# A change to a kernel

A Trainium2 kernel in raw Bass. Each change is traced through the code before it is run; then its result is given, and at the end why.

## The inputs

From the reference program:

~~~python
D_MODEL = 2048
BATCH = 1
SEQ = 256
DEPTH = 1
DEC_BATCH = 8
DEC_SEQ = 8
PAST_LEN = 256
PAGE_SIZE = 128
HEAD_DIM = 128
NSA_HEADS = 8
NSA_KV_HEADS = 2
NSA_GROUP = NSA_HEADS // NSA_KV_HEADS
CMP_LEN = 32
CMP_STRIDE = 16
SEL_BLOCK = 64
SEL_TOP_N = 16
WINDOW = 512
FORCE_BONUS = 1.0e4
MOBA_HEADS = 4
MOBA_BLOCK = 256
MOBA_TOP_K = 3
MEM_HEADS = 4
N_MEM = 256
NSA_Q_BLOCK = 64
MOBA_Q_BLOCK = 32
NSA_WIDTH = NSA_HEADS * HEAD_DIM
NSA_KV_WIDTH = NSA_KV_HEADS * HEAD_DIM
MOBA_WIDTH = MOBA_HEADS * HEAD_DIM
MEM_WIDTH = MEM_HEADS * HEAD_DIM
N_BRANCH = 3
IN_SPLITS = (NSA_WIDTH, 2 * NSA_KV_WIDTH, 2 * NSA_KV_WIDTH, 2 * NSA_KV_WIDTH, 3 * NSA_HEADS, NSA_WIDTH,
             MOBA_WIDTH, 2 * MOBA_WIDTH, MOBA_WIDTH, MEM_WIDTH, MEM_WIDTH, N_BRANCH * D_MODEL)
IN_WIDTH = sum(IN_SPLITS)
RMS_EPS = 1e-6
NEG_INF = -1e30
kernel_name = 'hybrid_nsa_moba_memory_step'
_drawn_inputs = setup_inputs
def setup_inputs(seed: int = 0) -> dict:
    key = jax.random.key(seed)
    ks = jax.random.split(key, 24)
    f32 = jnp.float32
    n_pages = PAST_LEN // PAGE_SIZE
    n_pool = (5 * DEC_BATCH * n_pages + 3) // 4
    win_rows = min(WINDOW, PAST_LEN)
    def nrm(k, shape, scale):
        return jax.random.normal(k, shape, f32) * scale
    page_table = jax.random.permutation(ks[0], n_pool)[:DEC_BATCH * n_pages].reshape(DEC_BATCH, n_pages).astype(jnp.int32)
    return {
        'x_prompt': nrm(ks[1], (BATCH, SEQ, D_MODEL), 1.0),
        'x_sample': nrm(ks[2], (DEC_BATCH, DEC_SEQ, D_MODEL), 1.0),
        'cache_cmp_kv': nrm(ks[3], (DEPTH, n_pool, PAGE_SIZE, 2, NSA_KV_HEADS, HEAD_DIM), 1.0),
        'cache_sel_kv': nrm(ks[4], (DEPTH, n_pool, PAGE_SIZE, 2, NSA_KV_HEADS, HEAD_DIM), 1.0),
        'cache_moba_kv': nrm(ks[5], (DEPTH, n_pool, PAGE_SIZE, 2, MOBA_HEADS, HEAD_DIM), 1.0),
        'cache_win_kv': nrm(ks[6], (DEPTH, DEC_BATCH, win_rows, 2, NSA_KV_HEADS, HEAD_DIM), 1.0),
        'cache_mem_kv': nrm(ks[7], (DEPTH, DEC_BATCH, N_MEM, 2, MEM_HEADS, HEAD_DIM), 1.0),
        'page_table': page_table,
        'mem_prompt': nrm(ks[8], (BATCH, N_MEM, D_MODEL), 1.0),
        'norm_g': 1.0 + nrm(ks[9], (DEPTH, D_MODEL), 0.1),
        'w_in': nrm(ks[10], (DEPTH, D_MODEL, IN_WIDTH), D_MODEL ** -0.5),
        'phi_pos': nrm(ks[11], (DEPTH, 2, CMP_LEN, HEAD_DIM), 0.1),
        'phi_w1': nrm(ks[12], (DEPTH, 2, CMP_LEN, HEAD_DIM, HEAD_DIM), (CMP_LEN * HEAD_DIM) ** -0.5),
        'phi_w2': nrm(ks[13], (DEPTH, 2, HEAD_DIM, HEAD_DIM), HEAD_DIM ** -0.5),
        'mem_norm_g': 1.0 + nrm(ks[14], (DEPTH, D_MODEL), 0.1),
        'w_mem_kv': nrm(ks[15], (DEPTH, D_MODEL, 2 * MEM_WIDTH), D_MODEL ** -0.5),
        'w_br_nsa': nrm(ks[16], (DEPTH, NSA_WIDTH, D_MODEL), NSA_WIDTH ** -0.5),
        'w_br_moba': nrm(ks[17], (DEPTH, MOBA_WIDTH, D_MODEL), MOBA_WIDTH ** -0.5),
        'w_br_mem': nrm(ks[18], (DEPTH, MEM_WIDTH, D_MODEL), MEM_WIDTH ** -0.5),
        'w_out': nrm(ks[19], (DEPTH, D_MODEL, D_MODEL), D_MODEL ** -0.5),
        'final_norm_g': 1.0 + nrm(ks[20], (D_MODEL,), 0.1),
    }
def setup_inputs(seed=0):
    import zlib
    import numpy as np
    out = dict(_drawn_inputs(seed))
    spreads = {}
    factors = {'phi_pos': 5.805}
    for name, (base, spread) in spreads.items():
        noise = np.random.default_rng([zlib.crc32(name.encode()), seed]).standard_normal(out[name].shape)
        drawn = base * np.exp(spread * noise) if base else spread * noise
        out[name] = jnp.asarray(drawn.astype(out[name].dtype))
    for name, factor in factors.items():
        out[name] = (out[name] * factor).astype(out[name].dtype)
    return out
~~~

## The kernel

This version passes the check below. Parts that the changes do not touch are left out, as marked.

~~~python
import numpy as np
import concourse.bass as bass
from concourse import mybir
from contextlib import ExitStack
P = 128
D_MODEL, SEQ, DEC_BATCH, DEC_SEQ, PAST, PAGE = 2048, 256, 8, 8, 256, 128
HD, NSA_H, GROUPS, MOBA_H, MEM_H, N_MEM = 128, 8, 2, 4, 4, 256
REP = NSA_H // GROUPS
CMP_LEN, CMP_STRIDE = 32, 16
N_CMP = SEQ // CMP_STRIDE - 1
EPS = 1e-6
NEG = -1e30
KB = D_MODEL // P
# ... lines 14 to 17 left out
KEYS_S = PAST + DEC_SEQ
SEQS = DEC_BATCH + 1
SCALE = HD ** -0.5
W_CMP, W_SEL, W_WIN, W_GN = 1024, 1536, 2048, 2560
W_ZN, W_QB, W_KB, W_ZB, W_QM, W_ZM, W_GM = 2584, 3608, 4120, 5144, 5656, 6168, 6680
NG = 3 * NSA_H
J_K, J_MEM, J_CMP, J_Q, J_PHI, J_V, J_Z, J_G0, J_MRG, J_OUT, J_END = 0, 4, 8, 10, 16, 20, 24, 32, 40, 64, 72
# ... lines 25 to 31 stand in the diff
i32 = mybir.dt.int32
ALU = mybir.AluOpType
ACT = mybir.ActivationFunctionType
AX = mybir.AxisListType.X
class Chain:
    def __init__(self, eng, sem):
        self.eng, self.sem, self.n, self.reg, self.per, self.at = eng, sem, 0, None, 0, 0
# ... lines 39 to 44 left out
    def add(self, ins):
# ... lines 46 to 50 left out
    def link(self, ins):
        self.wait(self.add(ins))
    def settle(self):
        self.n, self.at = self.n + self.at, 0
def build(nc, A):
    ctx = ExitStack()
    with ctx:
# ... lines 58 to 67 left out
        def fixed(name, shape, dt=f32):
            t = at(name, shape, dt, top[0])
            top[0] += -(-4 * int(np.prod(shape[1:])) // 32) * 32
            return t
# ... lines 72 to 76 left out
        ident = fixed("ident", [P, P])
        ones = fixed("ones", [P, P])
# ... lines 79 to 89 left out
        st = fixed("st", [P, 16])
# ... lines 91 to 173 left out
        bt = fixed("bt", [P, 3, TOK])
        top[0] = Z_
        y_t = fixed("y_t", [P, KB, TOK])
        y_out = fixed("y_out", [P, 2, KB, HALF])
        y_sq = fixed("y_sq", [P, 2, TOK])
        y_ss = fixed("y_ss", [P, TOK])
# ... lines 180 to 185 stand in the diff
        vnew_dram = nc.dram_tensor("vnew_scratch", [N_SMP, 8 * P], f32, kind="Internal").ap()
        def two(name):
            return [sem(f"{name}{u}") for u in range(2)]
        raw_ready, hi_ready, lo_ready, mm_done, w_free = [two(n) for n in ("raw_ready", "hi_ready", "lo_ready", "mm_done", "w_free")]
        v_out, g12_rdy = two("v_out"), two("g12_rdy")
        m_in, raw1_in = [[sem(f"{name}{n}") for n in range(4)] for name in ("m_in", "raw1_in")]
# ... lines 192 to 194 left out
        (gains_in, ones_rdy, wg0_rdy, hi1_rdy, lo1_rdy, x_squared, m_squared, x_summed, m_summed, ss_done, rms_v, rms_r, hi_x, lo_x, hi_m, lo_m, gn_in, gn_rdy, gn_done, gn_copied,
         consts_in, g_turned, g_tanh, g_rows, pages_in, cmp_in, cmp_in2, c_hi_rdy, c_lo_rdy, c_half, mem_back, pos_in, own_cmp, hid_x, hid_e, hid_rdy, kc_done,
         kc_rdy, im_v, im_r, im_rdy, v_turned, v_rows_rdy, kv_out, gate_wr, gate_rd, vnew_wr, win_wr) = [sem(n) for n in (
             "gains_in ones_rdy wg0_rdy hi1_rdy lo1_rdy x_squared m_squared x_summed m_summed ss_done rms_v rms_r hi_x lo_x hi_m lo_m gn_in gn_rdy gn_done gn_copied "
             "consts_in g_turned g_tanh g_rows pages_in cmp_in cmp_in2 c_hi_rdy c_lo_rdy c_half mem_back pos_in own_cmp hid_x hid_e hid_rdy kc_done "
             "kc_rdy im_v im_r im_rdy v_turned v_rows_rdy kv_out gate_wr gate_rd vnew_wr win_wr").split()]
        (s_ready, vc_rdy, max_rdy, exp_done, p_ready, pt_ready, pt_copied, o_ready, o_copied, z_rdy, z_tanh, z_done, g0_rdy,
         smp_saved, pt_win_copied) = [sem(n) for n in ("s_ready vc_rdy max_rdy exp_done p_ready pt_ready pt_copied o_ready "
                                        "o_copied z_rdy z_tanh z_done g0_rdy smp_saved pt_win_copied").split()]
        (b_staged, kt_in, vs_in, bs_ready, bvc_rdy, bmax_rdy, bexp_done, bp_ready, bpt_ready, bpt_copied, brow_ready,
# ... lines 205 to 213 stand in the diff
        def one(t, idx, n=TOK, first=0):
            return t[:, bass.ds(idx, 1), first:first + n].rearrange("p a c -> p (a c)")
        def positions(half):
            return slice(0, CMP_STRIDE) if half is None else slice(half * CMP_STRIDE // 2, (half + 1) * CMP_STRIDE // 2)
        def raw_blocks(c, q0, q1, half):
            return cmp_t[:, c, q0:q1, :].rearrange("p q (g s n) -> p (q g) s n", g=PAGES, s=CMP_STRIDE)[:, :, positions(half), :]
# ... lines 220 to 233 left out
        def _(sp):
            def weight_tile(u, j):
                sp.wait_ge(lo_ready[u], j + 1)
                sp.dma_start(raw[:, u, :, :].rearrange("p k c -> p (k c)"),
                             A["stream"][bass.ds(j * 2 + u, 1), :, :].rearrange("a p c -> p (a c)")
                             ).then_inc(raw_ready[u], 16)
            def weight_tiles(j0, j1):
                with sp.Fori(j0, j1) as j:
                    for u in range(2):
                        weight_tile(u, j)
            def memory_rows(n):
                sp.dma_start(m_t[:, 4 * n:4 * n + 4, :], A["m_t"][:, 4 * n:4 * n + 4, :]).then_inc(m_in[n], 16)
            def page_of(b, n):
                return sp.value_load(pages[0:1, b * PAGES + n:b * PAGES + n + 1], min_val=0, max_val=A["n_pool"] - 1)
            def compression_page(b, n):
                page = page_of(b, n)
                for c in range(2):
                    sp.dma_start(cmp_t[:, c, 2 * b:2 * b + 2, n * PAGE:(n + 1) * PAGE],
                                 A["cmp_pages"][bass.ds(page, 1), c, :, :, :].rearrange("a p g r -> p (a g) r")).then_inc(cmp_in if b < FIRST_SEQS else cmp_in2, 16)
            for u in range(2):
                sp.sem_inc(raw_ready[u], 16)
            for n, (k0, k1) in enumerate(HEAD):
                sp.dma_start(raw[:, 0, k0:k1, :].rearrange("p k c -> p (k c)"), A["stream"][0, :, k0 * P:k1 * P]).then_inc(raw0_in[n], 16)
                if n:
                    sp.dma_start(x_t[:, (k0 + k1) // 2:k1, :], A["x_t"][:, (k0 + k1) // 2:k1, :]).then_inc(x_in[n], 16)
            for n in range(4):
                sp.dma_start(raw[:, 1, 4 * n:4 * n + 4, :].rearrange("p k c -> p (k c)"),
                             A["stream"][1, :, 4 * n * P:(4 * n + 4) * P]).then_inc(raw1_in[n], 16)
            sp.wait_ge(mm_done[0], 2)
# ... lines 263 to 268 left out
            for u in range(2):
                sp.wait_ge(mm_done[u], J_MEM + 5)
            sp.wait_ge(pages_in, 16)
# ... lines 272 to 277 left out
            sp.wait_ge(lo_ready[1], J_V + 1)
            for n in range(4):
                sp.dma_start(raw[:, 1, 4 * n:4 * n + 4, :].rearrange("p k c -> p (k c)"),
                             A["stream"][2 * J_V + 1, :, 4 * n * P:(4 * n + 4) * P]).then_inc(v_raw_in[n], 16)
            sp.sem_inc(raw_ready[1], 16)
            weight_tiles(J_V + 1, J_Z + 1)
            weight_tile(0, J_Z + 1)
            def load_keys(b):
                for n in range(PAGES):
                    page = page_of(b, n)
                    sp.dma_start(kt_nsa[:, 0:2, n * PAGE:(n + 1) * PAGE],
                                 A["sel_k"][bass.ds(page, 1)].rearrange("a p g r -> p (a g) r")).then_inc(kt_in, 16)
                    sp.dma_start(kt_moba[:, :, n * PAGE:(n + 1) * PAGE],
                                 A["moba_k"][bass.ds(page, 1)].rearrange("a p g r -> p (a g) r")).then_inc(kt_in, 16)
                sp.dma_start(kt_nsa[:, 2:4, 0:PAST], A["win_k"][b]).then_inc(kt_in, 16)
                sp.dma_start(kt_mem[:], A["mem_k"][b]).then_inc(kt_in, 16)
            def load_values(b):
                for n in range(PAGES):
                    page = page_of(b, n)
                    sp.dma_start(vs_sel[:, n, :], A["sel_v"][bass.ds(page, 1)].rearrange("a p c -> p (a c)")).then_inc(vs_in, 16)
                    sp.dma_start(vs_moba[:, n, :], A["moba_v"][bass.ds(page, 1)].rearrange("a p c -> p (a c)")).then_inc(vs_in, 16)
                sp.dma_start(vs_win[:], A["win_v"][b].rearrange("n p c -> p n c")).then_inc(vs_in, 16)
                sp.dma_start(vs_mem[:], A["mem_v"][b].rearrange("n p c -> p n c")).then_inc(vs_in, 16)
                sp.dma_start(vs_new[0:DEC_SEQ, :], vnew_dram[b * DEC_SEQ:(b + 1) * DEC_SEQ, :]).then_inc(vs_in, 16)
            for i in range(NSA_H):
                weight_tile(1, J_Z + i + 1)
                if i == NSA_H - 1:
                    sp.wait_ge(o_ready, NSA_H)
                    sp.wait_ge(vnew_wr, 16)
                    sp.wait_ge(new_zero, 1)
                    load_values(0)
                weight_tile(0, J_Z + i + 2)
                if i == NSA_H - 2:
                    sp.wait_ge(s_ready, 3 * NSA_H)
                    sp.wait_ge(kv_out, 32)
                    sp.wait_ge(smp_saved, 2)
                    load_keys(0)
                if i == NSA_H - 1:
                    sp.wait_ge(bs_ready, 3)
                    load_keys(1)
            for b in range(DEC_BATCH):
                weight_tile(1, J_G0 + b + 1)
                if b + 1 < DEC_BATCH:
                    sp.wait_ge(brow_ready, b + 1)
                    load_values(b + 1)
                weight_tile(0, J_G0 + b + 2)
                if b + 2 < DEC_BATCH:
                    sp.wait_ge(bs_ready, 3 * (b + 2))
# ... lines 326 to 335 stand in the diff
                pool.sem_inc(v_out[u], 16)
            pool.wait_ge(x_in[3], 32)
            pool.dma_start(w_gn[:], A["w_gn"]).then_inc(gn_in, 16)
            pool.dma_start(fold[:], A["fold"]).then_inc(gn_in, 16)
            pool.wait_ge(mm_done[1], 4)
            pool.dma_start(pages[:], A["page_table"]).then_inc(pages_in, 16)
            for dst, name in ((w_phi2, "phi_w2"), (dist, "dist"), (mask_cmp, "mask_cmp"),
                              (vis_cmp, "vis_cmp"), (slopes, "slopes"), (ident, "ident")):
                pool.dma_start(dst[:], A[name]).then_inc(consts_in, 16)
# ... lines 345 to 359 left out
            pool.dma_start(cmp_t[:, :, 2 * SEQS, :], A["phi_pos"]).then_inc(pos_in, 16)
            for u in range(2):
                pool.wait_ge(w_free[u], J_CMP + 2 + 1)
            pool.dma_start(A["mem_out"][0:4].rearrange("t p c -> p t c"), kv_t[:, 12:16, 0:N_MEM]).then_inc(kv_out, 16)
            pool.dma_start(A["kv_out"][0:12].rearrange("t p c -> p t c"), kv_t[:, 0:12, :]).then_inc(kv_out, 16)
# ... lines 365 to 376 left out
            for dst, name in ((bias_nsa, "bias_nsa"), (bias_moba, "bias_moba")):
                pool.dma_start(dst[:], A[name]).then_inc(bias_in, 16)
# ... lines 379 to 391 left out
            for n in range(DEC_BATCH):
                pool.wait_ge(mm_done[1], J_MRG + 2 * n + 2)
                pool.dma_start(A["win_old"][n], A["cache_win"][n]).then_inc(win_wr, 16)
            for u in range(2):
                pool.wait_ge(mm_done[u], J_OUT + 1)
            pool.dma_start(y_t[:], A["x_t"]).then_inc(y_in, 16)
            pool.wait_ge(mrg_rdy, KB)
            nc.gpsimd.memset(y_ss[:], 0.0).then_inc(y_sums, 1)
            with pool.Fori(0, KB // 2 - 1) as k:
                for u in range(2):
                    pool.wait_ge(w_free[u], k + (J_OUT + 2))
# ... lines 403 to 408 stand in the diff
                pool.wait_ge(v_out[u], 16 * 7)
        @block.scalar
        def _(act):
            def split_hi(u, j):
                act.wait_ge(raw_ready[u], j * 16 + 16)
                act.wait_ge(mm_done[u], j + 1)
                nc.scalar.activation(w_hi[:, u], raw[:, u], ACT.Copy).then_inc(hi_ready[u], 1)
            act.sem_inc(v_rows_rdy, 2)
            act.dma_start(gains[:], A["gains"]).then_inc(gains_in, 16)
            for n, (k0, k1) in enumerate(HEAD):
                last = (k0 + k1) // 2 if n else k1
                act.dma_start(x_t[:, k0:last, :], A["x_t"][:, k0:last, :]).then_inc(x_in[n], 16)
            act.sem_inc(x_in[0], 16)
            def high_part(hi, x, gain, k0, k1, done):
                for kb in range(k0, k1):
                    nc.scalar.activation(hi[:, kb, :], x[:, kb, :], ACT.Identity, scale=gains[:, gain, kb:kb + 1]).then_inc(done, 1)
# ... lines 425 to 427 left out
            nc.scalar.activation(st[:, 15:16], ones[:, 0:1], ACT.Identity)
            act.wait_ge(gains_in, 16)
            def first_high(n):
                act.wait_ge(raw1_in[n], 16)
                nc.scalar.activation(w_hi[:, 1, 4 * n:4 * n + 4], raw[:, 1, 4 * n:4 * n + 4], ACT.Copy).then_inc(hi1_rdy, 1)
            for n, (k0, k1) in enumerate(HEAD):
                act.wait_ge(x_in[n], 32)
                high_part(h_hi, x_t, 0, k0, k1, hi_x)
# ... lines 436 to 456 left out
            nc.scalar.activation(inv[:], rt[:, 0, :], ACT.Sqrt).then_inc(rms_r, 1)
# ... lines 458 to 463 left out
            nc.scalar.activation(inv_m[:], rt[:, 0, 0:N_MEM], ACT.Sqrt).then_inc(rms_r, 1)
            act.wait_ge(im_v, 1)
            nc.scalar.activation(st[:, 10:12], st[:, 8:10], ACT.Sqrt).then_inc(im_r, 1)
            act.wait_ge(g_turned, 1)
            nc.scalar.activation(gate_rows[:], P0[:, 0:384].rearrange("p (n c) -> p n c", c=P)[:, :, 0:NG],
                                 ACT.Tanh, scale=0.5).then_inc(g_tanh, 1)
            def turned_v(u, n, idx, m, new):
# ... lines 471 to 474 left out
                nc.scalar.activation(v_rows[:, :, bass.ds(idx * P, P)],
                                     tb[:, 0:256].rearrange("p (n d) -> p n d", n=2), ACT.Copy).then_inc(v_rows_rdy, 1)
                act.dma_start(A["kv_out"][bass.ds(m + 12, 1)].rearrange("a p c -> p (a c)"), v_tmp[:, u, :]).then_inc(v_out[u], 16)
# ... lines 478 to 486 left out
            for n in range(2):
                nc.scalar.activation(mem_rows[:, n, :], (S2, OB)[n][:], ACT.Copy, scale=st[:, 10 + n:11 + n]).then_inc(v_rows_rdy, 2)
            act.wait_ge(v_rows_rdy, 2 + 4)
            for n in range(2):
                act.dma_start(A["memv_out"][n * P:(n + 1) * P], mem_rows[:, n, :]).then_inc(v_out[n], 16)
# ... lines 492 to 495 left out
            def cmp_high(c, q0, q1, half=None):
                src, dst = raw_blocks(c, q0, q1, half), high_blocks(q0, q1, half)
                nc.scalar.activation(dst, src, ACT.Copy).then_inc(c_hi_rdy, 1)
# ... lines 499 to 508 left out
            def hidden_tanh(c):
                act.wait_ge(hid_x, c + 1)
                nc.scalar.activation(he[:, c, 0:270], hx[:, c, 0:270], ACT.Tanh, scale=0.5).then_inc(hid_e, 1)
# ... lines 512 to 524 left out
            for n in range(4):
                act.wait_ge(v_raw_in[n], 16)
                nc.scalar.activation(w_hi[:, 1, 4 * n:4 * n + 4], raw[:, 1, 4 * n:4 * n + 4], ACT.Copy).then_inc(v_hi_rdy, 1)
# ... lines 528 to 533 left out
            def softmax_rows(p, n, bias):
                nc.scalar.activation(p, p, ACT.Exp, bias=bias, accum_out=sums[:, n:n + 1]).then_inc(exp_done, 1)
# ... lines 536 to 550 left out
            def sample_exps(b):
                act.wait_ge(bmax_rdy, b * 3 + 1)
                nc.scalar.activation(pb_nsa[:, 0:KEYS_S], pb_nsa[:, 0:KEYS_S], ACT.Exp, bias=nmx[:, 0:1], accum_out=sums[:, 0:1]).then_inc(bexp_done, 1)
# ... lines 554 to 556 left out
                nc.scalar.activation(pb_moba[:, 0:KEYS_S], pb_moba[:, 0:KEYS_S], ACT.Exp, bias=nmx[:, 2:3], accum_out=sums[:, 2:3]).then_inc(bexp_done, 1)
                act.wait_ge(bmax_rdy, b * 3 + 3)
                nc.scalar.activation(pb_mem[:], S2[:, 0:N_MEM], ACT.Exp, bias=nmx[:, 3:4], accum_out=sums[:, 3:4]).then_inc(bexp_done, 1)
            def z_tanh_tile(u, i):
# ... lines 561 to 564 left out
                nc.scalar.activation(z_tmp[:], z_t[:, i * 2 + u, :], ACT.Tanh, scale=0.5).then_inc(z_tanh, 1)
# ... lines 566 to 569 left out
            for i in range(NSA_H):
                act.wait_ge(pt_ready, i * 3 + 2)
                nc.scalar.activation(pt_ab[:, 1, :], P1[:], ACT.Copy).then_inc(pt_win_copied, 1)
                z_tanh_tile(0, i)
                act.wait_ge(o_ready, i + 1)
                nc.scalar.activation(o_t[:, i, 0:SEQ], OB[:, 0:SEQ], ACT.Copy)
                nc.scalar.activation(o_t[:, i + NSA_H, 0:SEQ], OB[:, SEQ:2 * SEQ], ACT.Copy).then_inc(o_copied, 1)
# ... lines 577 to 581 left out
            def gate0_tile(u, b):
                split_hi(u, b + (J_G0 + 1))
                act.wait_ge(w_free[u], b + (J_G0 + 2))
                nc.scalar.activation(g0_t[:, b * 2 + u, :], g0_t[:, b * 2 + u, :], ACT.Tanh, scale=0.5).then_inc(g0_rdy, 1)
            for b in range(DEC_BATCH):
# ... lines 587 to 590 left out
                nc.scalar.activation(o_win[:], OB[:, 64:P], ACT.Copy).then_inc(bo_copied, 1)
                nc.scalar.activation(o_t[:, NSA_H:HEADS, SEQ + b * DEC_SEQ:SEQ + (b + 1) * DEC_SEQ],
                                     OB[:, P:3 * P].rearrange("p (h t) -> p h t", t=32)[:, :, 0:DEC_SEQ], ACT.Copy).then_inc(bo_copied, 1)
                gate0_tile(1, b)
            def oz_high(h0, h1):
                for h in range(h0, h1):
                    act.wait_ge(oz_rdy, h + 1)
                    nc.scalar.activation(oz_hi[:, h, :], oz[:, h % 2, :], ACT.Copy).then_inc(oz_hi_rdy, 1)
            oz_high(0, 4)
            for k in range(KB // 2):
                for br in range(2):
                    for u in range(2):
                        split_hi(u, k * 3 + (J_MRG + br + 1))
                        act.wait_ge(w_free[u], k * 3 + (J_MRG + br + 2))
                        nc.scalar.activation(g12[:, u, br, :], g12[:, u, br, :], ACT.Tanh, scale=0.5).then_inc(g12_rdy[u], 1)
                        if k == 0 and br * 2 + u < 3:
                            oz_high(4 + 4 * (br * 2 + u), 8 + 4 * (br * 2 + u))
                for u in range(2):
                    split_hi(u, k * 3 + (J_MRG + 3))
                    act.wait_ge(mrg_rdy, k * 2 + u + 1)
                    nc.scalar.activation(mrg_hi[:, k * 2 + u, :], bt[:, 0, :], ACT.Copy).then_inc(mrg_hi_rdy, 1)
            def gained_block(kb):
                act.wait_ge(w_free[kb % 2], kb // 2 + (J_OUT + 2))
                nc.scalar.activation(y_out[:, :, kb, :], y_t[:, kb, :].rearrange("p (h c) -> p h c", h=2), ACT.Copy,
                                     scale=gains[:, 2, kb:kb + 1]).then_inc(y_gained, 1)
            def gained_half(u, h):
                kb = KB - 2 + u
                act.wait_ge(y_put, 2 * h + u + 1)
                nc.scalar.activation(y_out[:, h, kb, :], y_t[:, kb, h * HALF:(h + 1) * HALF], ACT.Copy, scale=gains[:, 2, kb:kb + 1]).then_inc(y_gained, 1)
            def squared_half(h):
                act.wait_ge(y_put, 2 * h + 1)
                nc.scalar.activation(y_last[:, 2 * h, :], y_t[:, KB - 2, h * HALF:(h + 1) * HALF], ACT.Square).then_inc(y_squared, 1)
            nc.scalar.activation(st[:, 14:15], ones[:, 0:1], ACT.Sqrt)
            for k in range(KB // 2 - 1):
                for u in range(2):
                    split_hi(u, k + (J_OUT + 1))
                    if k:
# ... lines 628 to 639 stand in the diff
            def split_lo(u, j):
                dve.wait_ge(hi_ready[u], j + 1)
                nc.vector.tensor_tensor(w_lo[:, u], raw[:, u], w_hi[:, u].bitcast(f32), ALU.subtract).then_inc(lo_ready[u], 1)
            for u in range(2):
                dve.sem_inc(lo_ready[u], 1)
                dve.sem_inc(w_free[u], 1)
            dve.sem_inc(hi_ready[0], 1)
            dve.sem_inc(lo_ready[0], 1)
            dve.sem_inc(mrg_lo_rdy, 1)
            nc.vector.memset(ones[:], 1.0).then_inc(ones_rdy, 1)
            def root_input(n, total, v_sem):
                nc.vector.tensor_scalar(rt[:, 0, 0:n], total, 1.0 / D_MODEL, EPS, ALU.mult, ALU.add).then_inc(v_sem, 1)
            def inverse_root(n, out, r_sem, count):
                v, t, y = rt[:, 0, 0:n], rt[:, 1, 0:n], out[:, 0:n]
                dve.wait_ge(r_sem, count)
                ch.link(nc.vector.reciprocal(y, y))
                ch.link(nc.vector.tensor_tensor(t, y, y, ALU.mult))
                ch.link(nc.vector.tensor_tensor(t, t, v, ALU.mult))
                ch.link(nc.vector.tensor_scalar(t, t, -0.5, 1.5, ALU.mult, ALU.add))
                ch.link(nc.vector.tensor_tensor(y, y, t, ALU.mult))
            def low_part(lo, x, hi, gain, k0, k1, ready, done):
                for kb in range(k0, k1):
                    dve.wait_ge(ready, kb + 1)
# ... lines 663 to 667 left out
            def gained(w, kbs, width):
                g = gains[:, 0, kbs].unsqueeze(2).to_broadcast([P, kbs.stop - kbs.start, width])
# ... lines 670 to 674 left out
            def add_quarter(sq, n, squared, summed):
                dve.wait_ge(squared, n + 1)
                nc.vector.tensor_tensor(sq[:, 0:4], sq[:, 0:4], sq[:, 4 * n:4 * n + 4], ALU.add).then_inc(summed, 1)
                dve.wait_ge(summed, n)
            def add_last(sq, total, summed):
                nc.vector.tensor_tensor(sq[:, 0:2], sq[:, 0:2], sq[:, 2:4], ALU.add).then_inc(summed, 1)
                dve.wait_ge(summed, 4)
                nc.vector.tensor_tensor(total, sq[:, 0, :], sq[:, 1, :], ALU.add).then_inc(summed, 1)
# ... lines 683 to 723 left out
            nc.vector.tensor_tensor(v_tmp[:, 0, :], P0[:, 0:TOK], inv[:], ALU.mult).then_inc(gn_copied, 1)
# ... lines 725 to 736 left out
            nc.vector.tensor_scalar(st[:, 8:10], P1[:, N_MEM:N_MEM + 2], 1.0 / D_MODEL, EPS, ALU.mult, ALU.add).then_inc(im_v, 1)
# ... lines 738 to 744 left out
            nc.vector.scalar_tensor_tensor(y, t, 1.5, y, ALU.add, ALU.mult).then_inc(im_rdy, 1)
            ch.settle()
            dve.wait_ge(g_tanh, 1)
            nc.vector.tensor_scalar(gate_rows[:], gate_rows[:], 0.5, 0.5, ALU.mult, ALU.add).then_inc(g_rows, 1)
# ... lines 749 to 752 left out
            for k in range(2):
                for u in range(2):
                    dve.wait_ge(mm_done[u], J_MEM + 2 + k)
                    nc.vector.tensor_tensor(kv_t[:, 12 + 2 * k + u, 0:N_MEM], ((S0, S1), W)[k][u][:, 0:N_MEM], inv_m[:], ALU.mult).then_inc(w_free[u], 1)
                    split_lo(u, J_MEM + 1 + k)
            def value_tile(u, j, m, n, scale):
                dve.wait_ge(mm_done[u], j + 2)
                dve.wait_ge(v_out[u], m * 16 + 16)
                nc.vector.tensor_tensor(v_tmp[:, u, 0:n], W[u][:, 0:n], scale[:, 0:n], ALU.mult).then_inc(w_free[u], 1)
# ... lines 762 to 776 left out
            def query_tile(u, j, slot):
                dve.wait_ge(mm_done[u], j + 2)
                nc.vector.scalar_tensor_tensor(slot, W[u][:, 0:TOK], SCALE, inv[:], ALU.mult, ALU.mult).then_inc(w_free[u], 1)
# ... lines 780 to 793 left out
            def hidden_in(c):
# ... lines 795 to 799 left out
                nc.vector.scalar_tensor_tensor(rows, second[:, 0:288].rearrange("p (q n) -> p q n", n=CMP_STRIDE)[:, :, 1:CMP_STRIDE],
                                               st[:, c:c + 1], rows, ALU.add, ALU.add).then_inc(hid_x, 1)
# ... lines 802 to 835 left out
            def prompt_softmax(i):
# ... lines 837 to 849 left out
                if i % REP == 0:
                    nc.vector.tensor_copy(vc_g[0:N_CMP, :], S1[0:N_CMP, 384:512]).then_inc(vc_rdy, 1)
# ... lines 852 to 877 left out
            def sample_softmax(b):
# ... lines 879 to 882 left out
                nc.vector.tensor_scalar_mul(nmx[:, 0:1], st[:, 2:3], -1.0).then_inc(bmax_rdy, 1)
# ... lines 884 to 886 left out
                nc.vector.tensor_scalar_mul(nmx[:, 2:3], st[:, 3:4], -1.0).then_inc(bmax_rdy, 1)
# ... lines 888 to 922 left out
            def z_gated(u, i):
                slot = z_t[:, i * 2 + u, :]
                dve.wait_ge(z_tanh, i * 2 + (u + 1))
                nc.vector.scalar_tensor_tensor(slot, z_tmp[:], 1.0, slot, ALU.add, ALU.mult).then_inc(z_done, 1)
            for i in range(NSA_H):
                dve.wait_ge(pt_ready, i * 3 + 1)
                nc.vector.tensor_copy(pt_ab[:, 0, :], P0[:]).then_inc(pt_copied, 1)
# ... lines 930 to 945 left out
            def gate0_scaled(u, b):
                dve.wait_ge(mm_done[u], b + (J_G0 + 2))
                nc.vector.tensor_tensor(g0_t[:, b * 2 + u, :], W[u][:, 0:TOK], inv[:], ALU.mult).then_inc(w_free[u], 1)
            dve.wait_ge(z_done, HEADS)
            for b in range(DEC_BATCH):
                dve.wait_ge(bpt_ready, b * 3 + 1)
                nc.vector.tensor_copy(ptb[0][:].rearrange("p n c -> p (n c)"), P0[:, 0:384]).then_inc(bpt_copied, 1)
                dve.wait_ge(bpt_ready, b * 3 + 2)
                nc.vector.tensor_copy(ptb[1][:].rearrange("p n c -> p (n c)"), P1[:, 0:384]).then_inc(bpt_copied, 1)
# ... lines 955 to 964 left out
                nc.vector.tensor_tensor(o_t[:, 0:NSA_H, SEQ + b * DEC_SEQ:SEQ + (b + 1) * DEC_SEQ],
                                        OB[:, 0:64].rearrange("p (h t) -> p h t", t=DEC_SEQ),
                                        o_win[:].rearrange("p (h t) -> p h t", t=DEC_SEQ), ALU.add).then_inc(bo_copied, 1)
                gate0_scaled(1, b)
                split_lo(1, b + (J_G0 + 1))
            def oz_split(h0, h1):
                for h in range(h0, h1, 2):
                    for u in range(2):
                        if h:
                            dve.wait_ge(oz_lo_rdy, h + u - 1)
                        nc.vector.scalar_tensor_tensor(oz[:, u, :], o_t[:, h + u, :], 0.5, z_t[:, h + u, :], ALU.mult,
                                                       ALU.mult).then_inc(oz_rdy, 1)
                    for u in range(2):
                        dve.wait_ge(oz_hi_rdy, h + u + 1)
                        nc.vector.tensor_tensor(oz_lo[:, h + u, :], oz[:, u, :], oz_hi[:, h + u, :].bitcast(f32),
                                                ALU.subtract).then_inc(oz_lo_rdy, 1)
# ... lines 981 to 983 left out
            for k in range(KB // 2):
                for br in range(2):
                    for u in range(2):
                        dve.wait_ge(mm_done[u], k * 3 + (J_MRG + br + 2))
                        nc.vector.tensor_tensor(g12[:, u, br, :], W[u][:, 0:TOK], inv[:], ALU.mult).then_inc(w_free[u], 1)
# ... lines 989 to 991 left out
                for u in range(2):
                    banks = ((S0, S1, S2), (P0, P1, OB))[u]
# ... lines 994 to 996 left out
                    dve.wait_ge(mrg_lo_rdy, k * 2 + (u + 1))
                    nc.vector.scalar_tensor_tensor(bt[:, 0, :], g0_t[:, k * 2 + u, :], 1.0, banks[0][:, 0:TOK], ALU.add, ALU.mult)
                    ch.link(nc.vector.scalar_tensor_tensor(bt[:, 1, :], g12[:, u, 0, :], 1.0, banks[1][:, 0:TOK], ALU.add, ALU.mult))
                    nc.vector.scalar_tensor_tensor(bt[:, 2, :], g12[:, u, 1, :], 1.0, banks[2][:, 0:TOK], ALU.add,
                                                   ALU.mult).then_inc(w_free[u], 1)
                    ch.link(nc.vector.tensor_tensor(bt[:, 0, :], bt[:, 0, :], bt[:, 1, :], ALU.add))
                    dve.wait_ge(w_free[u], k * 3 + (J_MRG + 4))
                    nc.vector.tensor_tensor(bt[:, 0, :], bt[:, 0, :], bt[:, 2, :], ALU.add).then_inc(mrg_rdy, 1)
                    split_lo(u, k * 3 + (J_MRG + 3))
                    dve.wait_ge(mrg_hi_rdy, k * 2 + (u + 1))
                    nc.vector.tensor_tensor(mrg_lo[:, k * 2 + u, :], bt[:, 0, :], mrg_hi[:, k * 2 + u, :].bitcast(f32),
                                            ALU.subtract).then_inc(mrg_lo_rdy, 1)
            def out_block(u, k):
                dve.wait_ge(mm_done[u], k + (J_OUT + 2))
                nc.vector.scalar_tensor_tensor(one(y_t, k * 2 + u), W[u][:, 0:TOK], 0.5, one(y_t, k * 2 + u), ALU.mult,
                                               ALU.add).then_inc(w_free[u], 1)
            split_lo(0, J_OUT + 1)
            dve.wait_ge(y_in, 16)
# ... lines 1015 to 1021 left out
            def half_added(u, h):
                slot = y_t[:, KB - 2 + u, h * HALF:(h + 1) * HALF]
                bk = ((P0, P1), (S2, OB))[h][u]
                ch.link(nc.vector.scalar_tensor_tensor(slot, bk[:, 0:HALF], 0.5, slot, ALU.mult, ALU.add))
                return nc.vector.scalar_tensor_tensor(slot, bk[:, HALF:TOK], 0.5, slot, ALU.mult, ALU.add)
            def low_added(u):
                slot = y_t[:, KB - 2 + u, :]
                return nc.vector.scalar_tensor_tensor(slot, W[u][:, 0:TOK], 0.5, slot, ALU.mult, ALU.add)
            def rest_summed(h):
                dve.wait_ge(y_sums, 2 * KB - 3)
                dve.wait_ge(y_squared, h + 1)
                return nc.vector.tensor_tensor(y_sum[:, h, :], y_ss[:, h * HALF:(h + 1) * HALF], y_last[:, 2 * h, :], ALU.add)
            def last_square(h):
                slot = y_t[:, KB - 1, h * HALF:(h + 1) * HALF]
                dve.wait_ge(y_put, 2 * h + 2)
                return nc.vector.tensor_tensor(y_last[:, 2 * h + 1, :], slot, slot, ALU.mult)
            v, y, t = st[:, 0:2], st[:, 3:5], st[:, 6:8]
            def mean(h):
                dve.wait_ge(y_ssd, h + 1)
                nc.vector.tensor_scalar(v, S0[:, 256 * h:256 * h + 2], 1.0 / D_MODEL, EPS, ALU.mult, ALU.add).then_inc(y_v, 1)
            def newton(h):
# ... lines 1043 to 1061 stand in the diff
            low_added(0).then_inc(y_put, 1)
            dve.wait_ge(y_half, 3)
            ch.link(half_added(1, 0))
            ch.link(rest_summed(0))
            dve.wait_ge(y_half, 4)
            low_added(1).then_inc(y_put, 1)
            ch.link(last_square(0))
            nc.vector.tensor_tensor(y_sum[:, 0, :], y_sum[:, 0, :], y_last[:, 1, :], ALU.add).then_inc(y_pres, 1)
            mean(0)
            newton(0)
            dve.wait_ge(y_half, 5)
            half_added(0, 1).then_inc(y_put, 1)
            scaled(0)
            rest_summed(1).then_inc(y_pres, 1)
            dve.wait_ge(y_half, 6)
            half_added(1, 1).then_inc(y_put, 1)
# ... lines 1078 to 1088 stand in the diff
            for u in range(2):
                pe.sem_inc(mm_done[u], 1)
            def part(u, j, hi, lo, n, kbs, out=None, first=0, last=KB - 1, spare=False):
                if kbs[0] == 0:
                    pe.wait_ge(lo_ready[u], j + 2)
                    if not spare:
                        pe.wait_ge(w_free[u], j + 1)
                out = W[u] if out is None else out
# ... lines 1097 to 1103 left out
            def turn_value(u, n, blocks):
                pe.wait_ge(v_rows_rdy, n + 1)
                for m, first in enumerate((0, P, TOK - P)[:blocks]):
                    mm = nc.tensor.transpose((P0, P1)[u][:, m * P:(m + 1) * P], v_tmp[:, u, first:first + P], ident[:])
                mm.then_inc(v_turned, 1)
            pe.wait_ge(ones_rdy, 1)
            for n in range(16):
                nc.tensor.matmul(P1[:, 0:P], ones[:], ones[:], start=True, stop=True)
            for n, (k0, k1) in enumerate(HEAD):
                pe.wait_ge(x_in[n], 32)
                pe.wait_ge(wg0_rdy, n + 1)
                for kb in range(k0, k1):
                    mm = nc.tensor.matmul(W[0][:, 0:TOK], raw[:, 0, kb, :], x_t[:, kb, :], start=(kb == 0), stop=(kb == KB - 1))
            mm.then_inc(mm_done[0], 1)
            for kb in range(KB):
# ... lines 1119 to 1121 left out
                nc.tensor.matmul(W[1][:, 0:TOK], w_hi[:, 1, kb, :], h_hi[:, kb, :], start=(kb == 0), stop=False)
                nc.tensor.matmul(W[1][:, 0:TOK], w_hi[:, 1, kb, :], h_lo[:, kb, :], start=False, stop=False)
                mm = nc.tensor.matmul(W[1][:, 0:TOK], w_lo[:, 1, kb, :], h_hi[:, kb, :], start=False, stop=(kb == KB - 1))
            mm.then_inc(mm_done[1], 1)
            pe.wait_ge(gn_rdy, 1)
            for m in range(4):
                for n in range(4):
                    mm = nc.tensor.matmul(P0[NGP * n:NGP * n + NGP, 0:TOK], w_gn[:, 4 * m + n, :], x_t[:, 4 * m + n, :],
                                          start=(m == 0), stop=(m == 3))
            mm.then_inc(gn_done, 1)
            part(0, 1, h_hi, h_lo, TOK, ALL, S0, spare=True)
            part(1, 1, h_hi, h_lo, TOK, ALL, S1, spare=True)
            pe.wait_ge(x_summed, 5)
            nc.tensor.matmul(P1[:, 0:TOK], ones[:], x_ss[:], start=True, stop=True).then_inc(ss_done, 1)
# ... lines 1136 to 1142 left out
            for n in range(2):
                nc.tensor.matmul(P1[:, N_MEM + n:N_MEM + n + 1], m_ss[:, n * P:(n + 1) * P], ones[:, 0:1], start=True, stop=True)
            nc.tensor.matmul(P1[:, 0:N_MEM], ones[:], m_ss[:], start=True, stop=True).then_inc(ss_done, 1)
            pe.wait_ge(gn_copied, 1)
            for m, first in enumerate((0, P, TOK - P)):
                mm = nc.tensor.matmul(P0[:, m * P:m * P + NGP], v_tmp[:, 0, first:first + P], fold[:], start=True, stop=True)
# ... lines 1149 to 1220 left out
            def prompt_scores(i):
                g = i // REP
                flat = kv_t[:].rearrange("p a c -> p (a c)")
                k0 = (g + 4) * TOK
                c0 = N_CMP + P
# ... lines 1226 to 1234 left out
                c1 = P if i < MOBA_H else SEQ
# ... lines 1236 to 1240 left out
            def prompt_turn(i):
# ... lines 1242 to 1254 left out
                else:
                    for kb in range(2):
                        for q in range(2):
                            c0 = P * (kb ^ (1 - q))
# ... lines 1259 to 1381 left out
            for k in range(KB // 2):
# ... lines 1383 to 1385 left out
                for u in range(2):
                    banks = ((S0, S1, S2), (P0, P1, OB))[u]
                    j = k * 3 + (J_MRG + 2)
                    for bk, h0, h1 in ((banks[0], 0, 8), (banks[1], 8, 12), (banks[2], 12, 16)):
                        if k == 0 and u == 0:
                            for h in range(h0, h1, 2):
                                pe.wait_ge(oz_lo_rdy, h + 2)
# ... lines 1393 to 1395 left out
            pe.wait_ge(mrg_lo_rdy, KB)
            part(0, J_OUT, mrg_hi, mrg_lo, TOK, range(0, KB - 1))
            pe.wait_ge(mrg_lo_rdy, KB + 1)
# ... lines 1399 to 1403 left out
            def half_part(u, h, kbs):
                out = ((P0, P1), (S2, OB))[h][u][:, 0:TOK].rearrange("p (n c) -> p n c", n=2)
                for kb in kbs:
                    mm = nc.tensor.matmul(out, w_hi[:, u, kb, :], mrg_both[:, :, kb, h * HALF:(h + 1) * HALF], start=(kb == 0), stop=(kb == KB - 1))
                if kbs[-1] == KB - 1:
                    mm.then_inc(y_half, 1)
            def low_part(u):
                for kb in ALL:
                    mm = nc.tensor.matmul(W[u][:, 0:TOK], w_lo[:, u, kb, :], mrg_hi[:, kb, :], start=(kb == 0), stop=(kb == KB - 1))
                mm.then_inc(y_half, 1)
            firsts = (0, HALF - P)
            def factor_products(h):
                for n, (c0, c1) in enumerate(((0, P), (P, HALF))):
                    pe.wait_ge(y_turned, 2 * h + n + 1)
                    mm = nc.tensor.matmul((S1, P0)[h][:, c0:c1], ones[:], y_diag[:, n, P - (c1 - c0):P], start=True, stop=True)
                mm.then_inc(y_inv, 1)
            for u in range(2):
                pe.wait_ge(hi_ready[u], J_END)
                pe.wait_ge(w_free[u], J_END)
                half_part(u, 0, ALL)
                pe.wait_ge(lo_ready[u], J_END + 1)
                low_part(u)
            half_part(0, 1, range(0, 10))
            pe.wait_ge(y_pres, 1)
            for n, first in enumerate(firsts):
                mm = nc.tensor.matmul(S0[:, n:n + 1], y_sum[:, 0, first:first + P], ones[:, 0:1], start=True, stop=True, skip_group_check=True)
            mm.then_inc(y_ssd, 1)
            half_part(0, 1, range(10, KB))
            half_part(1, 1, range(0, 9))
            factor_products(0)
            half_part(1, 1, range(9, KB))
            pe.wait_ge(y_v, 1)
            pe.wait_ge(y_pres, 2)
            for n, first in enumerate(firsts):
                nc.tensor.matmul(S0[:, 256 + n:257 + n], y_sum[:, 1, first:first + P], ones[:, 0:1], start=(n == 0), stop=False, skip_group_check=True)
            pe.wait_ge(y_pres, 3)
# ... lines 1440 to 1445 stand in the diff
    from concourse.bass_utils import run_bass_kernel_spmd
    a = {k: np.asarray(v) for k, v in inputs.items()}
    n_pool = a["cache_sel_kv"].shape[1]
    def tiles(m, c0, n):
        return m[:, c0:c0 + n * P].reshape(KB, P, n, P).transpose(2, 1, 0, 3).reshape(n, P, KB * P)
    w_in = a["w_in"][0]
    w_br = np.concatenate([a["w_br_nsa"][0], a["w_br_moba"][0], a["w_br_mem"][0]], 0)
# ... lines 1453 to 1486 left out
    x = np.concatenate([a["x_prompt"].reshape(SEQ, D_MODEL), a["x_sample"].reshape(N_SMP, D_MODEL)], 0)
# ... lines 1488 to 1491 left out
    host = {
# ... lines 1493 to 1495 left out
        "m_t": blocks_t(a["mem_prompt"].reshape(N_MEM, D_MODEL)),
# ... lines 1497 to 1512 left out
    A, arrays = {"n_pool": n_pool}, {}
    for name, v in host.items():
        arrays["in_" + name] = np.ascontiguousarray(v)
        A[name] = nc.dram_tensor("in_" + name, v.shape, mybir.dt.from_np(v.dtype), kind="ExternalInput").ap()
    for name, shape in out_shapes.items():
        A[name] = nc.dram_tensor("out_" + name, shape, f32, kind="ExternalOutput").ap()
# ... lines 1519 to 1524 left out
        both = np.stack([kv[:, ks], kv[:, vs]], 1)
# ... lines 1526 to 1535 left out
~~~

## The check

Each version is built for the chip and then run in the instruction-level simulator with its race detector on. The run must end, and the outputs must be finite and agree with the reference within bounds. A version can fail by a data race, a semaphore race, a deadlock, NaN or inf, wrong values, a read of memory that it has not written, or a refusal by the build. The simulator fills memory that was never written with NaN and refuses most reads of bytes that still belong to an earlier tile. The race detector takes semaphore waits and drains, with what follows from them, as order. Queue order serves between TensorE's matmuls and transposes, except in the row-tile case below; on another engine it does not order a compute instruction's write after an earlier compute instruction's read, whatever the distance. It also counts as data races, when nothing orders them, two engines on one PSUM bank and 32-partition quadrant, reads included; two matmuls from different row tiles of one tiling mode into one bank and quadrant; and two Pool instructions in which different Q7 cores both read or both write the same 16 partitions, the cores being counted from each operand's start partition. A wait on an engine's compute instruction covers its earlier compute instructions. Most reads of SBUF or PSUM bytes last written under another tensor's name are refused, padding included.

## Change 1, to the kernel above

~~~diff
--- before.py
+++ after.py
@@ -25,7 +25,8 @@
 NGP = 32
 FIRST_SEQS = 5
 HALF = TOK // 2
-OUT_PARTS = ((0, 0, 2), (0, 2, 6), (0, 6, 8), (0, 8, 12), (0, 12, 16), (1, 0, 4), (1, 4, 8), (1, 8, 12), (1, 12, 14), (1, 14, 16))
+OUT_DVE = ((0, 0, 2), (0, 2, 6), (1, 4, 8), (1, 8, 12), (1, 12, 14), (1, 14, 16))
+OUT_POOL = ((0, 6, 11), (0, 11, 16), (1, 0, 4))
 HEAD = ((0, 2), (2, 4), (4, 8), (8, 12), (12, 16))
 f32 = mybir.dt.float32
 f32r = mybir.dt.float32r
@@ -180,6 +181,7 @@
         y_last = fixed("y_last", [P, 4, HALF])
         y_sum = fixed("y_sum", [P, 2, HALF])
         y_diag = fixed("y_diag", [P, 2, P])
+        y_fac = fixed("y_fac", [P, 2, HALF])
         bank = [ctx.enter_context(nc.psum_tensor(f"bank{n}", [P, 512], f32)) for n in range(8)]
         W, (S0, S1, S2, P0, P1, OB) = bank[:2], bank[2:]
         gate_dram = nc.dram_tensor("gate_scratch", [N_SMP, NG], f32, kind="Internal").ap()
@@ -205,9 +207,9 @@
          brow_copied, bo_ready, bo_copied, pad_zero, new_zero, pc_zero, pb_zero, bias_in) = [
             sem(n) for n in ("b_staged kt_in vs_in bs_ready bvc_rdy bmax_rdy bexp_done bp_ready bpt_ready bpt_copied "
                              "brow_ready brow_copied bo_ready bo_copied pad_zero new_zero pc_zero pb_zero bias_in").split()]
-        (oz_rdy, oz_hi_rdy, oz_lo_rdy, mrg_rdy, mrg_hi_rdy, mrg_lo_rdy, y_in, y_sums, y_half, y_put, y_pres, y_squared, y_ssd, y_v, y_r, y_turned, y_inv, y_gained, y_rdy, y_wr) = [
+        (oz_rdy, oz_hi_rdy, oz_lo_rdy, mrg_rdy, mrg_hi_rdy, mrg_lo_rdy, y_in, y_sums, y_half, y_put, y_pres, y_squared, y_ssd, y_v, y_r, y_turned, y_inv, y_fac_rdy, y_gained, y_rdy, y_rdy_pool, y_wr) = [
             sem(n) for n in ("oz_rdy oz_hi_rdy oz_lo_rdy mrg_rdy mrg_hi_rdy mrg_lo_rdy y_in y_sums y_half y_put y_pres y_squared y_ssd y_v y_r "
-                             "y_turned y_inv y_gained y_rdy y_wr").split()]
+                             "y_turned y_inv y_fac_rdy y_gained y_rdy y_rdy_pool y_wr").split()]
         dve_chain = sem("dve_chain")
         carrier = sem("carrier")
         block = ctx.enter_context(nc.Block())
@@ -326,10 +328,17 @@
                     load_keys(b + 2)
             weight_tile(1, J_MRG + 1)
             weight_tiles(J_MRG + 2, J_END)
-            for n, (h, k0, k1) in enumerate(OUT_PARTS):
-                sp.wait_ge(y_rdy, n + 1)
+            def store(ready, parts, n):
+                h, k0, k1 = parts[n]
+                sp.wait_ge(ready, n + 1)
                 sp.dma_start(A["y_out"][h, :, k0:k1, :], y_out[:, h, k0:k1, :]).then_inc(y_wr, 16)
-            sp.wait_ge(y_wr, 16 * len(OUT_PARTS))
+            for n in range(2):
+                store(y_rdy, OUT_DVE, n)
+            for n in range(2):
+                store(y_rdy_pool, OUT_POOL, n)
+            for n in range(2, len(OUT_DVE)):
+                store(y_rdy, OUT_DVE, n)
+            sp.wait_ge(y_wr, 16 * (len(OUT_DVE) + len(OUT_POOL)))
         @block.gpsimd
         def _(pool):
             for u in range(2):
@@ -403,6 +412,14 @@
                     nc.gpsimd.tensor_tensor(y_sq[:, u, :], one(y_t, k * 2 + u), one(y_t, k * 2 + u), ALU.mult).then_inc(y_sums, 1)
                     pool.wait_ge(y_sums, k * 4 + (2 * u + 2))
                     nc.gpsimd.tensor_tensor(y_ss[:], y_ss[:], y_sq[:, u, :], ALU.add).then_inc(y_sums, 1)
+            def scaled(n):
+                h, k0, k1 = OUT_POOL[n]
+                out = y_out[:, h, k0:k1, :]
+                pool.wait_ge(y_gained, KB if h == 0 else KB + 2)
+                pool.wait_ge(y_fac_rdy, h + 1)
+                nc.gpsimd.tensor_tensor(out, out, y_fac[:, h, :].unsqueeze(1).to_broadcast([P, k1 - k0, HALF]), ALU.mult).then_inc(y_rdy_pool, 1)
+            for n in range(len(OUT_POOL)):
+                scaled(n)
             pool.wait_ge(win_wr, 16 * DEC_BATCH)
             pool.wait_ge(kv_out, 32)
             for u in range(2):
@@ -628,12 +645,21 @@
                         gained_block(2 * k - 2 + u)
             for kb in range(KB - 4, KB - 2):
                 gained_block(kb)
+            def factor_out(h):
+                act.wait_ge(y_inv, h + 1)
+                nc.scalar.activation(y_fac[:, h, :], (S1, P0)[h][:, 0:HALF], ACT.Copy).then_inc(y_fac_rdy, 1)
             for h in range(2):
                 squared_half(h)
+                if h:
+                    factor_out(0)
                 gained_half(0, h)
                 gained_half(1, h)
-                act.wait_ge(y_v, h + 1)
-                nc.scalar.activation(st[:, 3:5], st[:, 0:2], ACT.Sqrt).then_inc(y_r, 1)
+                act.wait_ge(y_ssd, h + 1)
+                nc.scalar.activation(st[:, 3:5], S0[:, 256 * h:256 * h + 2], ACT.Sqrt, scale=1.0 / D_MODEL, bias=st[:, 13:14]).then_inc(y_r, 1)
+            factor_out(1)
+            act.wait_ge(y_rdy_pool, 3)
+            h, k0, k1 = OUT_POOL[2]
+            act.dma_start(A["y_out"][h, :, k0:k1, :], y_out[:, h, k0:k1, :]).then_inc(y_wr, 16)
         @block.vector
         def _(dve):
             ch = Chain(dve, dve_chain)
@@ -1043,19 +1069,20 @@
                 dve.wait_ge(y_r, h + 1)
                 ch.link(nc.vector.reciprocal(y, y))
                 ch.link(nc.vector.scalar_tensor_tensor(t, y, -0.5, y, ALU.mult, ALU.mult))
-                ch.link(nc.vector.tensor_tensor(t, t, v, ALU.mult))
-                ch.link(nc.vector.scalar_tensor_tensor(y, t, 1.5, y, ALU.add, ALU.mult))
+                nc.vector.tensor_scalar(t[:, 0:1], t[:, 0:1], v[:, 0:1], 1.5, ALU.mult, ALU.add)
+                ch.link(nc.vector.tensor_scalar(t[:, 1:2], t[:, 1:2], v[:, 1:2], 1.5, ALU.mult, ALU.add))
                 if h:
                     dve.wait_ge(y_inv, 1)
                 for n in range(2):
-                    nc.vector.tensor_scalar_mul(y_diag[:, n, :], ident[:], st[:, 3 + n:4 + n]).then_inc(y_turned, 1)
+                    nc.vector.tensor_scalar(y_diag[:, n, :], ident[:], y[:, n:n + 1], t[:, n:n + 1], ALU.mult, ALU.mult).then_inc(y_turned, 1)
             def scaled(n):
-                h, k0, k1 = OUT_PARTS[n]
+                h, k0, k1 = OUT_DVE[n]
                 out = y_out[:, h, k0:k1, :]
                 dve.wait_ge(y_gained, KB if h == 0 else KB + 2)
                 dve.wait_ge(y_inv, h + 1)
                 nc.vector.tensor_tensor(out, out, (S1, P0)[h][:, 0:HALF].unsqueeze(1).to_broadcast([P, k1 - k0, HALF]),
                                         ALU.mult).then_inc(y_rdy, 1)
+            nc.vector.memset(st[:, 13:14], EPS)
             dve.wait_ge(y_half, 1)
             ch.link(half_added(0, 0))
             dve.wait_ge(y_half, 2)
@@ -1078,11 +1105,8 @@
             last_square(1).then_inc(y_pres, 1)
             scaled(1)
             mean(1)
-            scaled(2)
             newton(1)
-            scaled(3)
-            scaled(4)
-            for n in range(5, len(OUT_PARTS)):
+            for n in range(2, len(OUT_DVE)):
                 scaled(n)
         @block.tensor
         def _(pe):
@@ -1440,6 +1464,8 @@
             for n, first in enumerate(firsts):
                 mm = nc.tensor.matmul(S0[:, 256 + n:257 + n], y_last[:, 3, first:first + P], ones[:, 0:1], start=False, stop=True, skip_group_check=True)
             mm.then_inc(y_ssd, 1)
+            for n in range(5):
+                nc.tensor.matmul(W[0][:, 0:P], ones[:], ones[:], start=True, stop=True)
             factor_products(1)
 def kernel(**inputs):
     import concourse.bacc as bacc
~~~

### Trace

1. The hunks in order.
- `OUT_PARTS` is replaced by `OUT_DVE` (6 parts) and `OUT_POOL` (3 parts).
- New SBUF `y_fac` [P, 2, HALF].
- New semaphores `y_fac_rdy` and `y_rdy_pool`.
- SP: `store(...)` over both lists, with `y_wr` awaited for the sum of both lengths.
- Pool: `scaled(n)` multiplies `y_out` by `y_fac`.
- ACT: `factor_out(h)` copies S1 or P0 to `y_fac`. The Sqrt now reads `S0[:, 256h:256h+2]` after `y_ssd`, with bias `st[:, 13:14]`. A third Pool part is stored from ACT.
- DVE: `newton` is reshaped, `scaled` uses `OUT_DVE`, a memset fills `st[:, 13:14]`, and the order of the scaled parts changes.
- PE: five extra matmuls into `W[0]` before `factor_products(1)`.

2. Output coverage. For h=0 the ranges are 0-2, 2-6, 6-11 and 11-16. For h=1 they are 0-4, 4-8, 8-12, 12-14 and 14-16. Every block appears once. SP stores 2 + 2 + 4 = 8 parts and ACT stores one, so `y_wr` reaches 9 * 16 = 144, and SP waits for 16 * (6 + 3) = 144. The total closes.

3. Space. With TOK = SEQ + 64 = 320 and HALF = 160, `y_fac` takes 2 * 160 * 4 = 1280 bytes in the region restarted at `top[0] = Z_`. Its neighbours in that layout are partly left out, so the total cannot be formed.

4. Newton arithmetic. t = -0.5*y*y, then t = t*v + 1.5, and the diagonal is ident*y*t. This matches y*(1.5 - 0.5*y*y*v). The scalars `v[:, 0:1]` and `t[:, n:n+1]` are fp32 [P, 1] operands, legal on VectorE. Is `v` ordered now that ACT no longer waits on `y_v`? `mean` writes `v` on DVE, and the `ch.link` on the reciprocal waits for a later DVE instruction, which covers `mean`. The unlinked `t[:, 0:1]` step is covered by the link on `t[:, 1:2]`.

5. The bias. `nc.vector.memset(st[:, 13:14], EPS)` precedes `y_pres` 1 on DVE. PE waits `y_pres` 1 before raising `y_ssd` to 1, and ACT waits on that before the Sqrt. The value is therefore written and ordered. Other users of column 13 in left-out lines are not visible.

6. The Sqrt input for h=0. ACT runs `act.wait_ge(y_ssd, 1)` and then reads `S0[:, 0:2]`. DVE runs `mean(0)`: `dve.wait_ge(y_ssd, h + 1)`, then a `tensor_scalar` reading `S0[:, 0:2]`. Does anything order these two reads? The removed line `act.wait_ge(y_v, h + 1)` held ACT behind `mean`, and its old Sqrt read SBUF `st[:, 0:2]`. Now both engines are released by the same increment. DVE's wait on `y_r` stands in `newton`, after `mean`, so it does not hold `mean` behind ACT. ACT has no wait on `y_v`. Before the wait, ACT's last ordering against DVE is `y_put` 2 through `gained_half(1, 0)`, which is earlier than `mean(0)`. The two reads cover one bank and all four quadrants, with no path either way. The Trainium skill's PSUM page counts ScalarE-read with VectorE-read on one bank and quadrant as a collision, and the check counts reads too. This is a finding.

7. h=1 is the same. Both engines take `y_ssd` 2 and read `S0[:, 256:258]`, columns of the same 2 KiB bank. DVE's `mean(1)` precedes its wait for `y_r` 2, so the pair is again unordered.

8. Could PE's second use of S0 meet ACT's first read? PE waits `y_pres` 2, from `rest_summed(1)`. That follows `newton(0)` on DVE, which waited `y_r` 1. ACT's first read is therefore complete, and this pair is ordered.

9. ACT's overwrite of `st[:, 3:5]` for h=1 needs `y_ssd` 2. That follows `y_pres` 3, incremented by DVE after the diagonal products of `newton(0)`. It is safe.

10. `factor_out(0)` on ACT waits `y_inv` 1 and reads S1. DVE's `scaled(0)` and `scaled(1)` wait `y_inv` 1 and `y_gained` 16, and read S1. Those 16 gains are 14 full blocks plus two halves for h=0, all before `factor_out(0)` on ACT. ACT's `squared_half(1)` waits `y_put` 3, which DVE raises immediately before `scaled(0)`. So `scaled(0)` can start together with the copy: a second ACT/DVE read pair on one bank.

11. For h=1, `factor_out(1)` reads P0 after `y_inv` 2, while `scaled(2)` on DVE reads P0 once `y_gained` is KB + 2 = 18 and `y_inv` is 2. ACT raises that gain before its Sqrt, so it orders nothing after it. This is a third pair of the same kind.

12. Pool. `scaled(0)` and `scaled(1)` wait `y_gained` 16 and `y_fac_rdy` 1, and `scaled(2)` waits 18 and 2. All operands are SBUF fp32, start at partition 0 and touch disjoint `y_out` ranges from DVE's. ACT writes each `y_fac` half before its increment.

13. Deadlock. `factor_out(0)` needs `y_inv` 1, which needs `y_turned` 2 from `newton(0)`, which needs `y_r` 1. ACT raised that in the h=0 trip. Up to `y_inv` 1, PE waits on nothing that ACT does later. `factor_out(1)` needs `newton(1)`, which needs `y_r` 2, issued before it. No cycle appears.

14. The dummy matmuls into `W[0]` follow PE's wait for `y_pres` 3, after DVE's `low_added(0)` read of W[0]. `ones` is initialised long before. This access is ordered.

15. Weighing. The arithmetic, counts and progress hold. The S0 read pair in step 6 comes first and has no ordering on any schedule, and steps 7, 10 and 11 repeat the pattern. The forecast is a PSUM bank conflict between ScalarE and VectorE, reported as a data race.

Verdict before the run: it fails with a data race (chance of passing: 4 in 100).

### Result

The version failed with a data race.

~~~text
PsumBankConflict: PSUM bank conflict (core 0): Activation READ(bank2) and the earlier DVE READ(bank2) both use PSUM bank 2, partitions 0-31, and nothing orders them: the earlier instruction is DVE instruction #886 and engine Activation is only synchronized with DVE instructions through #885.
Prior Instruction I-4360 : DVE TensorScalarPtr wait:S[y_ssd]>=1 out=[dt.float32@st_67_set:[[16, 128], [1, 2]]] in=[dt.float32@bank2_set:[[512, 128], [1, 2]], 0.00048828125, 0.000001] op0=AluOpType.mult reverse0=False op1=AluOpType.add reverse1=False apply_transpose=False is_tensor_scalar_addr=False is_scalar_tensor_tensor=False is_tensor_tensor_scan=False negate_second_output=False  update:S[y_v]++1
Current Instruction I-2617 : ACT Activation wait:S[y_ssd]>=1 out=[dt.float32@st_67_set+3:[[16, 128], [1, 2]]] in=[dt.float32@bank2_set:[[512, 128], [1, 2]], dt.float32@st_67_set+13:[[16, 128], [1, 1]], 0.00048828125, 0] func=ActivationFunctionType.Sqrt  update:S[y_r]++1
~~~

## Trying a fix

Step 6 found it: DVE #886, `mean(0)`, and the Activation `Sqrt` both read bank2 (S0) after `y_ssd` >= 1, with ACT synchronized only through #885. Steps 7, 10 and 11 name the other pairs. ACT needs `y_v`; `scaled` on DVE needs `y_fac_rdy`.

~~~diff
--- before.py
+++ after.py
@@ -655,5 +655,5 @@
                 gained_half(0, h)
                 gained_half(1, h)
-                act.wait_ge(y_ssd, h + 1)
+                act.wait_ge(y_v, h + 1)
                 nc.scalar.activation(st[:, 3:5], S0[:, 256 * h:256 * h + 2], ACT.Sqrt, scale=1.0 / D_MODEL, bias=st[:, 13:14]).then_inc(y_r, 1)
             factor_out(1)
@@ -1080,5 +1080,5 @@
                 out = y_out[:, h, k0:k1, :]
                 dve.wait_ge(y_gained, KB if h == 0 else KB + 2)
-                dve.wait_ge(y_inv, h + 1)
+                dve.wait_ge(y_fac_rdy, h + 1)
                 nc.vector.tensor_tensor(out, out, (S1, P0)[h][:, 0:HALF].unsqueeze(1).to_broadcast([P, k1 - k0, HALF]),
                                         ALU.mult).then_inc(y_rdy, 1)
~~~

`y_v` puts each Sqrt read of S0 after `mean`, and `y_fac_rdy` puts DVE's S1 and P0 reads after ACT's copies; both waits still carry PE's writes. The new risk is a cycle: `factor_out(0)` needs `y_put` 3, raised before `scaled(0)`, and `factor_out(1)` needs only `newton(1)`, before `scaled(2)`. None closes. Column 13 of `st` and the place of `y_fac` rest on left-out lines, so a hidden fault remains possible, but passing is likelier. Chance of passing: 87 in 100.

The patched version passed the check.

The pass confirms that the two waits leave no unordered read pair on S0, S1 or P0 that the check reports; the patched version was not run on a chip. It is a cure. It gives up the overlap of `mean` with the Sqrt and of `scaled` with the copies. Running `mean` after the `y_r` wait, with ACT's wait left on `y_ssd`, would order the S0 pairs too; together with ACT's wait on `y_v` it would deadlock. "`factor_out(1)` needs only `newton(1)`" is too narrow: `y_inv` 2 comes from PE's `factor_products(1)`.

## Why change 1 failed

The deciding rule is in the check and on the Trainium skill's PSUM page: two engines on one bank and quadrant need order, reads included. Before the change, ACT's Sqrt read SBUF behind a wait on DVE, and only DVE read the factors in S1 and P0.

A chip is exposed too. One increment releases both reads, and that page reports that overlapping ScalarE and VectorE reads of one bank and quadrant raise `PSUM_COLLISION` and mostly return wrong data. Whether these two-element reads overlap on silicon is not run.

The trace in hindsight. The forecast was right. Step 6 decided it, naming the reported pair and the lost `y_v` wait.

Step 3 left the space total open because of omitted lines, and step 5 left other users of column 13 open; the patched version keeps both `y_fac` and that bias column and passes, which settles them for the check.

The further pairs in steps 7, 10 and 11 were not reported, since the run stopped first. The patched version orders all of them, so no run shows what the first wait alone would have left.

To carry over. When a change makes an engine read a PSUM bank and quadrant that another engine also reads, check that a wait orders the two reads against each other; waits of both on the common producer do not.
